# A change to a kernel

A Trainium2 kernel in raw Bass. Each change is traced through the code before it is run; then its result is given, and at the end why.

## The inputs

From the reference program:

~~~python
D_MODEL = 1024
BATCH = 1
SEQ = 512
DEPTH = 2
GRID_W = 64
CTX_LEN = 256
N_MIXERS = 2
N_ATTN_LAYERS = (DEPTH + N_MIXERS - 1) // N_MIXERS
N_RET_LAYERS = DEPTH // N_MIXERS
HEAD_DIM = 64
N_HEADS = D_MODEL // HEAD_DIM
N_KV_HEADS = N_HEADS // 4
GQA_GROUP = N_HEADS // N_KV_HEADS
WINDOW = 128
ATTN_BLOCK = 128
ATTN_PROJ = (N_HEADS + 2 * N_KV_HEADS) * HEAD_DIM
RET_HEADS = D_MODEL // 256
RET_QK_DIM = D_MODEL // RET_HEADS
RET_V_DIM = 2 * D_MODEL // RET_HEADS
RET_VWIDTH = 2 * D_MODEL
RET_CHUNK = 128
RET_PROJ = 2 * D_MODEL + 2 * RET_VWIDTH
D_FF = -(-8 * D_MODEL // (3 * 256)) * 256
ROPE_BASE = 10000.0
EPS = 1e-6
NEG_INF = -1e30
N_GROUPS = 4
GROUP_W = D_MODEL // N_GROUPS
HEADS = 4
HEAD_DIM_2 = GROUP_W // HEADS
CHUNK = 128
DIFF_QK = HEAD_DIM_2 // 2
ROT_HALF = DIFF_QK // 2
ROPE_THETA = 10000.0
Q_BLOCK = 128
D_FF_2 = 2816
G_AU, G_AV, G_BX, G_BB, G_BC, G_CF, G_DQ, G_DK, G_DV = range(9)
IN_COLS = 9 * GROUP_W
KV_COL0 = G_DK * GROUP_W
def setup_inputs(seed=0):
    out = dict(first_inputs(seed))
    for name, value in second_inputs(seed + 1).items():
        if name != "x":
            out[name + "_2"] = value
    return out
def setup_inputs(seed=0):
    import zlib
    import numpy as np
    out = dict(_drawn_inputs(seed))
    spreads = {}
    factors = {'norm1_g': 6.986,
     'norm2_g': 5.839,
     'attn_q_norm': 8.0,
     'attn_k_norm': 8.0,
     'attn_sink': 8.0,
     'ret_gn_g': 8.0,
     'norm1_g_2': 5.331,
     'norm2_g_2': 26.606,
     'gmlp_bs_2': 64.0,
     'lambda_q1_2': 41.89,
     'lambda_k1_2': 5.937,
     'lambda_q2_2': 119.643,
     'lambda_k2_2': 8.0,
     'subln_g_2': 200.0,
     'final_g_2': 23.787,
     'gmlp_ws_2': 2.704}
    for name, (base, spread) in spreads.items():
        noise = np.random.default_rng([zlib.crc32(name.encode()), seed]).standard_normal(out[name].shape)
        drawn = base * np.exp(spread * noise) if base else spread * noise
        out[name] = jnp.asarray(drawn.astype(out[name].dtype))
    for name, factor in factors.items():
        out[name] = (out[name] * factor).astype(out[name].dtype)
    return out
~~~

## The kernel

This version passes the check below. Parts that the changes do not touch are left out, as marked.

~~~python
from contextlib import ExitStack
import concourse.bass as bass
from concourse import mybir
import numpy as np
ALU = mybir.AluOpType
ACT = mybir.ActivationFunctionType
F32 = mybir.dt.float32
F32R = mybir.dt.float32r
BF16 = mybir.dt.bfloat16
AX = mybir.AxisListType.X
P = 128
D = 1024
KT = D // P
S = 512
L = 256
T = S + L
FF = 2816
FT = FF // P
CHUNKS = ((5, 4, 4, 4, 5), (7, 7, 8), (5, 4, 4, 4, 5), (7, 7, 8))
LAST = [len(c) - 1 for c in CHUNKS]
# ... lines 21 to 28 stand in the diff
NA = 6 * D // 512
A0 = 4
EPS = 1e-6
UNIT = KT * P
ALL = ((0, S, 0), (S, T, 1))
IMG = ((0, S, 0),)
U0 = -(S + P)
NU = L + S - U0
NB = 5 * P + 1
FIRST_PARTS = [0, 2, 1, *range(3, NA)]
FIRST_ADA = (30720, 38912, 63488, 87584)
class Signals:
    def __init__(self, nc, ctx, values, final):
        self.nc, self.ctx, self.values, self.final = nc, ctx, values, final
        self.handles, self.n = {}, {}
    def handle(self, name):
        if name not in self.handles:
            self.handles[name] = self.ctx.enter_context(self.nc.semaphore(name))
            self.n[name] = 0
        return self.handles[name]
    def up(self, name, event, by=1):
        h = self.handle(name)
        self.n[name] += by
        self.values[name, event] = self.n[name]
        return h, by
    def __call__(self, name, event):
        v = self.values[name, event] if self.final else self.values.get((name, event), 1)
        return self.handle(name), v
def start(l, ch):
    return sum(CHUNKS[l][:ch])
def plain(l, ch):
    return (2 if ch == 0 else 0) if l in HALVED else CHUNKS[l][ch]
def halves_order(l, ch):
    js = range(plain(l, ch), CHUNKS[l][ch])
    out = []
    for j in js:
        if j == js[0]:
            out += [(j, 1), (j, 2), (j, 6), (j, 7), (j, 5)]
        elif j < js[-1]:
            out += [(j, 1), (j - 1, 3), (j - 1, 4), (j, 6), (j, 7), (j, 2), (j, 5)]
        else:
            out += [(j, 1), (j - 1, 3), (j - 1, 4), (j, 6), (j, 7), (j, 5), (j, 2), (j, 4), (j, 3)]
    return out
def side(l, j, nj):
    return (nj - 1 - j) % 2 if l in HALVED else 0
def plan_units():
    units, first = [], {}
    def add(key, tensor, indices, n):
        first[key] = len(units)
        units.extend((tensor, i, n) for i in indices)
    def ffn(l):
        for ch, nj in enumerate(CHUNKS[l]):
            c0 = start(l, ch)
            add(("up", l, ch), f"win{l}", range(2 * c0, 2 * (c0 + nj)), UNIT)
            add(("down", l, ch), f"wdn{l}_{ch}", range(KT), nj * P)
    add("qkv", "wqkv", range(12), UNIT)
    add(("out", 0), "wo0", range(KT), UNIT)
    ffn(0)
    add("ret", "wret", range(64), UNIT)
    ffn(1)
    for l in (2, 3):
        add(("zin", l), f"zin{l}", range(18), UNIT)
        add(("out", l), f"zout{l}", range(KT), UNIT)
        ffn(l)
    return units, first
class Weights:
    def __init__(self):
        self.units, self.first = plan_units()
        self.keys, self.place, self.before, self.pairs = [], {}, {}, []
        self.at, self.held = 0, [None] * 4
        plain_to = {}
        for l in HALVED:
            for ch in range(len(CHUNKS[l])):
                plain_to[self.first["up", l, ch] + 2 * plain(l, ch)] = (l, ch)
        u = 0
        while u < len(self.units):
            if u in plain_to:
                l, ch = plain_to[u]
                up = self.first["up", l, ch]
                for j, i in halves_order(l, ch):
# ... lines 109 to 120 left out
        self.before[key] = max(held)[1] if held else None
# ... lines 122 to 346 left out
    return tag in ("0b", "1a", "2b")
def tail_tiles(tag):
    return {"1b": ((4, 5), (6, 7)), "2a": ((), (7,)), "0a": ((), ())}.get(tag, ((6,), (7,)))
def tail_place(ps, tag, v, g):
    a, b, _ = groups(tag)[g]
    if context_first(tag):
        return ps[v][:, a:b]
    return ps[v][:, 512 * g:512 * g + b - a]
def alone(tag):
    return 4 if tag == "1b" else KT - 1
def square_place(M, tag, k):
    return M.SQ4[k - 4] if tag == "1b" else M.WK[k % 2]
def half_banks(ps, s):
    return [bank(ps, b)[:, 0:Q] for b in ((0, 1, 2), (5, 4, 3))[s]]
def gate_place(ps, jj):
    return ps[2 if jj == 1 else 0]
def piece(tag, k, g):
    return (tag, k, g) if k in sum(tail_tiles(tag), ()) else (tag, k)
def kept(tag):
    return tag in [f"{l}b" for l in HALVED]
def norm_tiles(M, tag):
    if kept(tag):
        return M.FRI, M.FRS
    return M.NORM[tag in ("1a", "2a", "3a", "final")][:2]
def scaled_tile(M, tag, g, k):
    a, b, _ = groups(tag)[g]
    if kept(tag):
        return M.TF[:, k, a:b]
    return M.NORM[tag in ("1a", "2a", "3a", "final")][2][(KT * g + k) % 5][:, 0:b - a]
def mean_place(ps, tag):
    return ps[0] if tag in ("1a", "2a", "3a") else ps[2]
QK = (8, 9, 0, 1, 2, 3, 4, 5, 6, 7)
V_PLACES = (0, 1, 2)
def v_place(ps, m):
    return bank(ps, V_PLACES[m // 2])[:, L * (m % 2):L * (m % 2) + L]
def ret_out(u, h):
    return u + 12 + 2 * (h < 3)
RV_BANKS = (4, 5, 6, 7, 0, 2)
RS_BANKS = (1, 3, 4, 5, 6, 7)
HEADS = 6 * 16
LAG = 3
MIX = (0, 1, 8, 9, 10, 11, 12, 13, 2, 6, 4, 3, 7, 5)
ROWS_AT, MIXED_AT = 8, 6
PACE = {2: 3, 3: 2}
def mix_place(p):
    return 2 + p + 2 * (p >= ROWS_AT)
def diff_heads(l):
    return [(q, h, 6 if q < 4 else 2, 0 if q < 4 else 4) for q in range(segments(l)[-1][1] // P) for h in range(4)]
def row_place(ps, m):
    return bank(ps, 4 + m // 2)[:, L * (m % 2):L * (m % 2) + L]
def keys(b):
    if b > 3:
        return [0, 1]
    return [1 + b] * (b > 0) + [2 + b, 0, 1] + [3 + b] * (b < 3)
def runs(tiles):
    out = []
    for at, k in enumerate(tiles):
        if out and out[-1][2] == 1 and k == out[-1][1] + 1:
            out[-1] = (out[-1][0], out[-1][1], 2)
        else:
            out.append((at, k, 1))
    return out
def ada_columns(l, v):
    return (0, 1) if l in (0, 2) or v < 2 * KT else (0,)
def ada_slots(f):
    at = {}
    wide, narrow = [(f + 1, v) for v in range(2 * KT)], [(f + 1, v) for v in range(2 * KT, NV)]
    if f == 1:
        tiles = iter(wide + narrow + EARLY)
        for ch, nj in enumerate(CHUNKS[f]):
            for j in range(nj):
                at["up", ch, j] = tuple(next(tiles) for _ in range(2 + (j < MORE[ch])))
            for m in range(KT if ch < 2 else 0):
                at["down", ch, m] = tuple(next(tiles) for _ in range(1))
        return at
    if f == 2:
        narrow = [t for t in wide + narrow if t not in EARLY]
    wide, narrow = iter(wide), iter(narrow)
    for ch, nj in enumerate(CHUNKS[f]):
        for j in range(nj):
# ... lines 427 to 433 stand in the diff
        for m in range(0 if ch else 1, KT - 2 if ch < 4 else 0):
            if f == 0 and (ch == 0 or m in (1, 3, 4, 5)[4 - WIDE_DOWN[ch]:]):
                at["down", ch, m] = (next(wide),)
            else:
                tile = next(narrow, None)
                if tile:
                    at["down", ch, m] = (tile,)
    return at
def ada_order(f):
    return list(sum(ada_slots(f).values(), ()))
def tensor_program(PE, M, on, FIRST):
    PS, HH, HL, WH, WL = M.PS, M.HH, M.HL, M.hi, M.lo
    def product(u, dst, src, nk, segs, after=None, ready=None, between=None):
        PE.wait_ge(*on("w_lo", u))
        if after:
            PE.wait_ge(*on(*after))
        hi, lo = src
        for k in range(nk):
            if between:
                between(k)
            if ready:
                PE.wait_ge(*on(ready[0], (*ready[1:], k)))
            for i, (w, h) in enumerate(((WH, hi), (WH, lo), (WL, hi))):
                for a, b, _ in segs:
                    mm = PE.matmul(dst[:, a:b], w(u)[:, k * P:(k + 1) * P], h[:, k, a:b],
                                   start=(k == 0 and i == 0), stop=(k == nk - 1 and i == 2))
        mm.then_inc(*on.up("product", u))
    def product_tiles(u, dst, tiles, segs):
        for k in tiles:
            for i, (w, h) in enumerate(((WH, HH), (WH, HL), (WL, HH))):
                for a, b, _ in segs:
                    mm = PE.matmul(dst[:, a:b], w(u)[:, k * P:(k + 1) * P], h[:, k, a:b],
                                   start=(k == 0 and i == 0), stop=(k == KT - 1 and i == 2))
        if k == KT - 1:
            mm.then_inc(*on.up("product", u))
    def product_groups(u, dst, tag, between):
        for g, (a, b, _) in enumerate(groups(tag)):
            side = ((0, 2), *((k, k + 1) for k in range(2, KT - 2)), (KT - 2, KT))
            for k0, k1 in side if g == context_first(tag) else ((0, KT),):
                for v in range(2):
                    if g == 0 and k0 == 0:
                        PE.wait_ge(*on("w_lo", u + v))
                    for k in range(k0, k1):
                        between(g, v, k)
                        if v == 0:
                            PE.wait_ge(*on("h_lo", (tag, g, k)))
                        for i, (w, h) in enumerate(((WH, HH), (WH, HL), (WL, HH))):
                            mm = PE.matmul(dst[v][:, a:b], w(u + v)[:, k * P:(k + 1) * P], h[:, k, a:b],
                                           start=(k == 0 and i == 0), stop=(k == KT - 1 and i == 2))
                    if g == 1 and k1 == KT:
                        mm.then_inc(*on.up("product", u + v))
    def product_tail(u, src, nk, tag, after):
        hi, lo = src
        for g, (a, b, _) in enumerate(groups(tag)):
            for v in range(2):
                if g == 0:
                    PE.wait_ge(*on("w_lo", u + v))
                    PE.wait_ge(*on(*after[v]))
                for k in range(nk):
                    beside_tail(tag, g, v, k)
                    for i, (w, h) in enumerate(((WH, hi), (WH, lo), (WL, hi))):
                        mm = PE.matmul(tail_place(PS, tag, v, g), w(u + v)[:, k * P:(k + 1) * P], h[:, k, a:b],
                                       start=(k == 0 and i == 0), stop=(k == nk - 1 and i == 2))
                mm.then_inc(*(on.up("product", u + v) if g else on.up("tail", (tag, v))))
    def mean_part(tag, g, i):
        a, b, _ = groups(tag)[g]
        left = KT - alone(tag)
        PE.wait_ge(*(on("squared", (tag, alone(tag) + i - 1, g)) if i else on("square_summed", piece(tag, alone(tag) - 1, g))))
        t = square_place(M, tag, alone(tag) + i - 1)[:, a:b] if i else M.WK[2][:, a:b]
        mm = PE.matmul(mean_place(PS, tag)[:, a:b], M.ONE[:, :], t, start=(i == 0), stop=(i == left))
        if i == left:
            mm.then_inc(*on.up("mean_square", (tag, g)))
    def beside_tail(tag, g, v, k):
        left = KT - alone(tag)
        last = len(tail_tiles(tag)[1])
        if g == 1 and v == 0 and k == 2:
            for i in range(left + 1 if context_first(tag) else left - last + 1):
                mean_part(tag, 0, i)
        if g == 1 and v == 0 and k == TAIL_AT and not context_first(tag):
            for i in range(left - last + 1, left + 1):
# ... lines 514 to 645 left out
        for ch, nj in enumerate(CHUNKS[l]):
# ... lines 647 to 1201 left out
        for ch, nj in enumerate(CHUNKS[l]):
# ... lines 1203 to 1775 left out
        up, gate, SF, before = M.WR[u % 3], M.WR[(u + 1) % 3], M.SF, W.pair_before[u]
# ... lines 1777 to 1903 left out
        for ch, nj in enumerate(CHUNKS[l]):
# ... lines 1905 to 2431 left out
    def ada(l, nb, half, buf, after=None):
# ... lines 2433 to 2440 left out
        for ch in range(len(CHUNKS[l])):
# ... lines 2442 to 2631 left out
        for ch, nj in enumerate(CHUNKS[l]):
# ... lines 2633 to 2661 left out
~~~

## The check

Each version is built for the chip and then run in the instruction-level simulator with its race detector on. The run must end, and the outputs must be finite and agree with the reference within bounds. A version can fail by a data race, a semaphore race, a deadlock, NaN or inf, wrong values, a read of memory that it has not written, or a refusal by the build. The simulator fills memory that was never written with NaN and refuses most reads of bytes that still belong to an earlier tile.

## Change 1, to the kernel above

~~~diff
--- before.py
+++ after.py
@@ -21,8 +21,8 @@
 HALVED = (0, 2)
 TAIL_AT = 4
 WIDE_DOWN = (0, 4, 4, 3)
-EARLY = [(3, v) for v in range(16)]
-MORE = (4, 0, 0)
+EARLY = [(3, v) for v in range(40)]
+MORE = (6, 6, 8)
 H = 512
 Q = 384
 NV = 6 * D // P
@@ -427,7 +427,7 @@
             if f == 0:
                 n = (2 if j == 4 else 0) if ch == 0 else 1 + (ch < 4 and j in (1, 2))
             else:
-                n = int(j == 4 if ch == 0 else j == 0 or ch == 4)
+                n = 0
             tiles = tuple(t for t in (next(narrow, None) for _ in range(n)) if t)
             if tiles:
                 at["up", ch, j] = tiles
~~~

### Trace

1. Hunk 1: `EARLY` grows from `(3, 0..15)` to `(3, 0..39)`, and `MORE` goes from `(4, 0, 0)` to `(6, 6, 8)`. These are the modulation tiles of layer 3 computed during layer 1's FFN, and the extra places for them beside the up products. Hunk 2: in `ada_slots(2)` the up products get `n = 0` tiles, leaving only the down products. No shape, PSUM bank or semaphore name changes directly. The slot maps of layers 1 and 2 do, and with them the lists built from `ada_order(1)` and `ada_order(2)`.

2. Constants: `NV = 6 * D // P` = 48 and `KT` = 8. `CHUNKS[1]` is `(7, 7, 8)` and `CHUNKS[2]` is `(5, 4, 4, 4, 5)`. A layer therefore needs 48 tiles, six parts of eight.

3. Old `ada_slots(1)`. The list `wide + narrow + EARLY` holds 16 + 32 + 16 = 64 tiles. Up places with `2 + (j < MORE[ch])`: 14 + 4, 14 and 16, total 48. Down places with `KT if ch < 2`: 16. That makes 64 of 64, so the passing code fits exactly.

4. New `ada_slots(1)`. The list holds 48 + 40 = 88 tiles.
   - Chunk 0, j = 0..5 take three each and j = 6 takes two: 20. Its downs take 8.
   - Chunk 1 is the same: 20 and 8.
   - Chunk 2, j = 0..7 take three each: 24. Its downs take none, since `ch < 2` is false.

   The total is 80. Could `next(tiles)` raise StopIteration? No, the list is longer than the demand. The iterator is instead left with eight tiles, and nothing in the function notices.

5. Which tiles are left? The first 48 consumed are layer 2's, then `(3, 0)` through `(3, 31)`. Left over are `(3, 32)` through `(3, 39)`.

6. Does `ada_slots(2)` pick them up? `narrow = [t for t in wide + narrow if t not in EARLY]` filters against all forty, leaving `(3, 40..47)`. `wide` there holds `(3, 0..15)`, but it is read only under `f == 0`. The up places are now zero. The down places are `range(1, 6)` for chunk 0 (5), then `range(0, 6)` for chunks 1 to 3 (18), none for chunk 4: 23. Eight are filled and fifteen get `None` from `next(narrow, None)`. Space was available, but the filter keeps the eight tiles out. The old count was 9 up + 23 down = 32 for 32 tiles, again exact.

7. Can another call cover them? `ada_slots(0)` emits only layer 1, and `ada_slots(f)` for f = 1 and 2 are the only printed sources of layer 3. `ada_order(f)` sums the slot values, so any order derived from it also lacks v = 32..39. Users of these lists in the engine programs are left out.

8. Are the tiles needed? They are the fifth of six parts of layer 3's modulation. The code that reads them is left out, but 32 of 32 plus 16 of 16 tiles were scheduled for layer 3 in the passing version.

9. What would meet the gap first? `Signals.__call__` returns `self.values[name, event] if self.final else self.values.get((name, event), 1)`. In the first recording a missing event yields 1. In the final recording an event that no `up` registered raises KeyError, so a wait tied to one of these tiles or to their part stops construction. If consumers wait only on a later tile or a total, the program would build and read columns that nothing wrote. The exact waits are left out.

10. Overwriting: is writing layer 3's tiles 16..31 during layer 1's FFN early enough to damage live values? The buffer choice and its waits are left out, so this stays open. The first 40 exclude part six, v = 40..47, which fits a plan that spares a last gate. Three tiles per up product also raise vector work and weight-load pace, with buffers not printed.

11. Weighing: eight required tiles are scheduled nowhere, certain on every schedule. The event table makes a missing producer a failure while the kernel is being constructed, ahead of any simulation. A read of unwritten columns is the next likeliest form. The forecast is a build refusal.

Verdict before the run: the build refuses it (chance of passing: 6 in 100).

### Result

The version read memory that it had not written, or went out of bounds.

~~~text
RuntimeError: Attempt to read data for sbuf tensor MOD_58 (id: 15) accessed memory that's partially uninitialized
~~~

## Trying a fix

Steps 5 to 7 found it: tiles `(3, 32)` to `(3, 39)` have no producer. The partly uninitialized `MOD_58` (id 15) is likely their modulation tensor, read as in step 9's second case. `EARLY` must equal the 32 places left after layer 2.

~~~diff
--- before.py
+++ after.py
@@ -22,5 +22,5 @@
 TAIL_AT = 4
 WIDE_DOWN = (0, 4, 4, 3)
-EARLY = [(3, v) for v in range(40)]
+EARLY = [(3, v) for v in range(32)]
 MORE = (6, 6, 8)
 H = 512
~~~

Layer 1 then has 48 + 32 = 80 tiles for its 80 places, and layer 2's filter leaves sixteen tiles, `(3, 32)` to `(3, 47)`, for 23 down places, so all 48 are scheduled. The larger `MORE` and the zero `n` stay. The risk is in left-out buffers and waits, which may not suit tiles 16 to 31 of layer 3 this early; the tile counts outweigh it. Chance of passing: 80 in 100.

The patched version passed the check.

The pass confirms that 32 early tiles suffice beside `MORE = (6, 6, 8)` and `n = 0`; it was not run on a chip. The patch cures the fault: all 48 tiles of layer 3 have a place. It takes `(3, 32)` to `(3, 39)` off the early list, for which layer 1 had no places in any case, so `EARLY` grows by 16 tiles and not 24. That `MOD_58` holds layer 3's modulation remains a guess at left-out lines.

## Why change 1 failed

The deciding rule comes from the code: `EARLY` must fill exactly the places layer 1 has left after layer 2's 48 tiles, here 80 - 48 = 32. A longer list loses tiles to the filter, and a shorter one exhausts `tiles`, whose `next(tiles)` has no default. Before the change the fit was exact, 64 for 64, so every tile that the filter dropped had been placed. A chip would very likely compute wrong values too (not run): the read would take whatever the unwritten bytes held.

The trace in hindsight. Steps 3 to 7 found the cause with correct counts. The ranking in step 11 went wrong. Step 9 rightly left both outcomes open, the KeyError and an unwritten read, and step 11 chose the build refusal without any printed wait bound to one of the missing tiles. Its sentence that the event table makes a missing producer a failure of construction holds only where a wait asks for that event. The printed code shows that the omission itself raises nothing: the iterator is left with items silently, and `next(narrow, None)` yields `None`. With the consumers' waits unprinted, the certain fact was eight values without a producer, which points to a read of unwritten memory.

Step 10's open question about early overwriting is not a fault that the patched version shows in simulation: it still places `(3, 16)` to `(3, 31)` in layer 1.

To carry over. When a work list is split between two phases and the second filters by the first's list, check that the first phase's places cover the whole list. If items that are read later are dropped silently, expect a read of unwritten memory, or of old values where the buffer was written before, unless a printed wait names the missing item.
